# PEER routing scratch: bf16 storage for the key-index table and the one-hot lookup buffer

A Trainium2 kernel in raw Bass, reviewed for correctness before it was run.

## The reference

~~~python
import functools
import jax, jax.numpy as jnp
from jax import lax
import numpy as np
D_MODEL = 1024
BATCH = 1
SEQ = 128
DEPTH = 2
DEC_BATCH = 1
DEC_SEQ = 256
PAST_LEN = 128
GRID_W = 64
CONV_W = D_MODEL
CONV_K = 3
NA_HEADS = 8
NA_HEAD_DIM = D_MODEL // NA_HEADS
NA_WIDTH = NA_HEADS * NA_HEAD_DIM
NA_MAX_ROWS = 8
NA_COLS = 16
COL_BLOCK = 16
COL_BAND = 2 * COL_BLOCK
FNET_GROUPS = 4
FNET_GROUP_DIM = D_MODEL // FNET_GROUPS
FNET_WIDTH = FNET_GROUPS * FNET_GROUP_DIM
N_BRANCH = 3
IN_SPLITS = (CONV_W, 2 * CONV_W, 3 * CONV_W,
             3 * CONV_W + NA_WIDTH, 3 * CONV_W + 2 * NA_WIDTH, 3 * CONV_W + 3 * NA_WIDTH,
             3 * CONV_W + 3 * NA_WIDTH + FNET_WIDTH)
IN_COLS = 3 * CONV_W + 3 * NA_WIDTH + FNET_WIDTH + N_BRANCH * D_MODEL
PEER_HEADS = 8
PEER_KEYS = 128
PEER_EXPERTS = PEER_KEYS * PEER_KEYS
PEER_KEY_DIM = 128
PEER_TOPK = 16
TOKEN_BLOCK = 128
Q_BLOCK = 128
N_MOD = 6
RMS_EPS = 1e-6
NEG_INF = -1e30
kernel_name = 'hybrid_natten_conv_fnet_peer_diffusion_step'
def rmsnorm(x, g):
    xf = x.astype(jnp.float32)
    y = xf * lax.rsqrt(jnp.mean(xf * xf, axis=-1, keepdims=True) + RMS_EPS)
    return (y * g.astype(jnp.float32)).astype(x.dtype)
def modulate(h, shift, scale):
    return h * (1 + scale) + shift
def short_conv(u, w):
    C = u.shape[-1]
    return lax.conv_general_dilated(u, w[:, None, :].astype(u.dtype), window_strides=(1,),
                                    padding=((CONV_K // 2, CONV_K // 2),),
                                    dimension_numbers=('NWC', 'WIO', 'NWC'),
                                    feature_group_count=C)
def fourier_mix(u):
    B, S, _ = u.shape
    ug = u.reshape(B, S, FNET_GROUPS, FNET_GROUP_DIM).astype(jnp.float32)
    f = jnp.fft.fft2(ug, axes=(1, 3), norm='ortho').real
    return f.reshape(B, S, FNET_WIDTH).astype(u.dtype)
def context_attention(q, k, v):
    B, S, H, dh = q.shape
    nb = S // Q_BLOCK
    scale = dh ** -0.5
    kf = k.astype(jnp.float32)
    vf = v.astype(jnp.float32)
    qb = q.astype(jnp.float32).reshape(B, nb, Q_BLOCK, H, dh).transpose(1, 0, 2, 3, 4)
    def one_block(qi):
        s = jnp.einsum('bqhd,bkhd->bhqk', qi, kf) * scale
        p = jax.nn.softmax(s, axis=-1)
        return jnp.einsum('bhqk,bkhd->bqhd', p, vf)
    o = lax.map(one_block, qb)
    return o.transpose(1, 0, 2, 3, 4).reshape(B, S, H * dh).astype(q.dtype)
def neighbourhood_attention(q, k, v, k_ctx, v_ctx, rpb):
    B, S, H, dh = q.shape
    rows = S // GRID_W
    kr = min(NA_MAX_ROWS, rows)
    ncb = GRID_W // COL_BLOCK
    scale = dh ** -0.5
    r = jnp.arange(rows)
    r0 = jnp.clip(r - kr // 2, 0, rows - kr)
    row_idx = r0[:, None] + jnp.arange(kr)
    j = jnp.arange(ncb)
    b0 = jnp.clip(j * COL_BLOCK - COL_BLOCK // 2, 0, GRID_W - COL_BAND)
    col_idx = b0[:, None] + jnp.arange(COL_BAND)
    qcol = j[:, None] * COL_BLOCK + jnp.arange(COL_BLOCK)
    c0 = jnp.clip(qcol - NA_COLS // 2, 0, GRID_W - NA_COLS)
    kcol = col_idx[:, None, :]
    in_win = (kcol >= c0[..., None]) & (kcol < c0[..., None] + NA_COLS)
    dr = row_idx - r[:, None] + (NA_MAX_ROWS - 1)
    dc = jnp.clip(kcol - qcol[..., None] + (NA_COLS - 1), 0, 2 * NA_COLS - 2)
    bias = rpb[:, dr[:, None, None, :, None], dc[None, :, :, None, :]]
    bias = jnp.transpose(bias, (1, 2, 3, 0, 4, 5)).astype(jnp.float32)
    bias = jnp.where(in_win[None, :, :, None, None, :], bias, NEG_INF)
    qg = q.astype(jnp.float32).reshape(B, rows, ncb, COL_BLOCK, H, dh)
    gather = lambda t: t.astype(jnp.float32).reshape(B, rows, GRID_W, H, dh)[
        :, row_idx[:, :, None, None], col_idx[None, None, :, :]]
    kg = gather(k)
    vg = gather(v)
    kc = k_ctx.astype(jnp.float32)
    vc = v_ctx.astype(jnp.float32)
    s_loc = jnp.einsum('brjqhd,brkjchd->brjqhkc', qg, kg) * scale + bias[None]
    s_ctx = jnp.einsum('brjqhd,blhd->brjqhl', qg, kc) * scale
    n_loc = kr * COL_BAND
    s = jnp.concatenate([s_loc.reshape(s_loc.shape[:5] + (n_loc,)), s_ctx], axis=-1)
    p = jax.nn.softmax(s, axis=-1)
    p_loc = p[..., :n_loc].reshape(s_loc.shape)
    p_ctx = p[..., n_loc:]
    o = (jnp.einsum('brjqhkc,brkjchd->brjqhd', p_loc, vg)
         + jnp.einsum('brjqhl,blhd->brjqhd', p_ctx, vc))
    return o.reshape(B, S, H * dh).astype(q.dtype)
def peer_ffn(h, w_pq, sub_keys, peer_u, peer_v):
    B, S, D = h.shape
    T = B * S
    hf = h.reshape(T, D)
    q = (hf @ w_pq).reshape(T, PEER_HEADS, 2, PEER_KEY_DIM)
    s = jnp.einsum('thpd,hpnd->thpn', q.astype(jnp.float32), sub_keys.astype(jnp.float32))
    s1, i1 = lax.top_k(s[:, :, 0], PEER_TOPK)
    s2, i2 = lax.top_k(s[:, :, 1], PEER_TOPK)
    cand_s = (s1[..., :, None] + s2[..., None, :]).reshape(T, PEER_HEADS, PEER_TOPK * PEER_TOPK)
    cand_i = (i1[..., :, None] * PEER_KEYS + i2[..., None, :]).reshape(T, PEER_HEADS, PEER_TOPK * PEER_TOPK)
    top_s, pos = lax.top_k(cand_s, PEER_TOPK)
    e_idx = jnp.take_along_axis(cand_i, pos, axis=-1).reshape(T, PEER_HEADS * PEER_TOPK)
    gate = jax.nn.softmax(top_s, axis=-1).reshape(T, PEER_HEADS * PEER_TOPK)
    nb = T // TOKEN_BLOCK
    HK = PEER_HEADS * PEER_TOPK
    def one_block(args):
        xb, ib, gb = args
        ub = jnp.take(peer_u, ib, axis=0).astype(jnp.float32)
        a = jnp.einsum('tkd,td->tk', ub, xb.astype(jnp.float32))
        a = jax.nn.gelu(a, approximate=False) * gb
        vb = jnp.take(peer_v, ib, axis=0).astype(jnp.float32)
        return jnp.einsum('tk,tkd->td', a, vb).astype(xb.dtype)
    out = lax.map(one_block, (hf.reshape(nb, TOKEN_BLOCK, D),
                              e_idx.reshape(nb, TOKEN_BLOCK, HK),
                              gate.reshape(nb, TOKEN_BLOCK, HK)))
    return out.reshape(B, S, D)
def trunk_layer(x, mod, lp, attend):
    (w_in, conv_w, w_conv_out, w_attn_out, w_four_out, w_o,
     g_mix, g_ffn, w_pq, sub_keys, peer_u, peer_v) = lp
    shift1, scale1, gate1, shift2, scale2, gate2 = mod
    B, S, _ = x.shape
    h = modulate(rmsnorm(x, g_mix), shift1, scale1)
    z = h @ w_in
    cb, cc, cx, q, k, v, f, gl = jnp.split(z, IN_SPLITS, axis=-1)
    y_conv = (cb * short_conv(cc * cx, conv_w)) @ w_conv_out
    q = q.reshape(B, S, NA_HEADS, NA_HEAD_DIM)
    k = k.reshape(B, S, NA_HEADS, NA_HEAD_DIM)
    v = v.reshape(B, S, NA_HEADS, NA_HEAD_DIM)
    y_att = attend(q, k, v) @ w_attn_out
    y_four = fourier_mix(f) @ w_four_out
    g = jax.nn.sigmoid(gl.astype(jnp.float32)).astype(x.dtype).reshape(B, S, N_BRANCH, D_MODEL)
    merged = g[:, :, 0] * y_conv + g[:, :, 1] * y_att + g[:, :, 2] * y_four
    x = x + gate1 * (merged @ w_o)
    h = modulate(rmsnorm(x, g_ffn), shift2, scale2)
    x = x + gate2 * peer_ffn(h, w_pq, sub_keys, peer_u, peer_v)
    return x, k, v
def setup_inputs(seed: int = 0) -> dict:
    key = jax.random.key(seed)
    ks = jax.random.split(key, 24)
    nrm = lambda k, shape, s: jax.random.normal(k, shape, jnp.float32) * s
    L = DEPTH
    return {
        'x_prompt': nrm(ks[0], (BATCH, SEQ, D_MODEL), 1.0),
        'x_sample': nrm(ks[1], (DEC_BATCH, DEC_SEQ, D_MODEL), 1.0),
        'cache_k': nrm(ks[2], (DEC_BATCH, DEPTH, PAST_LEN, NA_HEADS, NA_HEAD_DIM), 1.0),
        'cache_v': nrm(ks[3], (DEC_BATCH, DEPTH, PAST_LEN, NA_HEADS, NA_HEAD_DIM), 1.0),
        'c': nrm(ks[4], (DEC_BATCH, D_MODEL), 1.0),
        'c_ctx': nrm(ks[5], (D_MODEL,), 1.0),
        'w_in': nrm(ks[6], (L, D_MODEL, IN_COLS), D_MODEL ** -0.5),
        'conv_w': nrm(ks[7], (L, CONV_K, CONV_W), CONV_K ** -0.5),
        'w_conv_out': nrm(ks[8], (L, CONV_W, D_MODEL), CONV_W ** -0.5),
        'rpb': nrm(ks[9], (L, NA_HEADS, 2 * NA_MAX_ROWS - 1, 2 * NA_COLS - 1), 0.1),
        'w_attn_out': nrm(ks[10], (L, NA_WIDTH, D_MODEL), NA_WIDTH ** -0.5),
        'w_four_out': nrm(ks[11], (L, FNET_WIDTH, D_MODEL), FNET_WIDTH ** -0.5),
        'w_o': nrm(ks[12], (L, D_MODEL, D_MODEL), D_MODEL ** -0.5),
        'g_mix': 1.0 + nrm(ks[13], (L, D_MODEL), 0.02),
        'g_ffn': 1.0 + nrm(ks[14], (L, D_MODEL), 0.02),
        'w_mod': nrm(ks[15], (L, D_MODEL, N_MOD * D_MODEL), D_MODEL ** -0.5),
        'b_mod': nrm(ks[16], (L, N_MOD * D_MODEL), 0.02),
        'w_pq': nrm(ks[17], (L, D_MODEL, PEER_HEADS * 2 * PEER_KEY_DIM), D_MODEL ** -0.5),
        'sub_keys': nrm(ks[18], (L, PEER_HEADS, 2, PEER_KEYS, PEER_KEY_DIM), PEER_KEY_DIM ** -0.5),
        'peer_u': nrm(ks[19], (L, PEER_EXPERTS, D_MODEL), D_MODEL ** -0.5),
        'peer_v': nrm(ks[20], (L, PEER_EXPERTS, D_MODEL), (PEER_HEADS * PEER_TOPK) ** -0.5),
        'g_final': 1.0 + nrm(ks[21], (D_MODEL,), 0.02),
    }
def reference(x_prompt, x_sample, cache_k, cache_v, c, c_ctx, w_in, conv_w, w_conv_out, rpb,
              w_attn_out, w_four_out, w_o, g_mix, g_ffn, w_mod, b_mod, w_pq, sub_keys,
              peer_u, peer_v, g_final):
    xp = x_prompt
    xs = x_sample
    ctx_k, ctx_v = [], []
    for l in range(DEPTH):
        lp = (w_in[l], conv_w[l], w_conv_out[l], w_attn_out[l], w_four_out[l], w_o[l],
              g_mix[l], g_ffn[l], w_pq[l], sub_keys[l], peer_u[l], peer_v[l])
        mod_ctx = (jax.nn.silu(c_ctx) @ w_mod[l] + b_mod[l]).reshape(N_MOD, 1, 1, D_MODEL)
        mod_lat = (jax.nn.silu(c) @ w_mod[l] + b_mod[l]).reshape(-1, N_MOD, D_MODEL)
        mod_lat = mod_lat.transpose(1, 0, 2)[:, :, None, :]
        xp, k_l, v_l = trunk_layer(xp, mod_ctx, lp, context_attention)
        ctx_k.append(k_l)
        ctx_v.append(v_l)
        attend_lat = functools.partial(neighbourhood_attention, k_ctx=cache_k[:, l],
                                       v_ctx=cache_v[:, l], rpb=rpb[l])
        xs, _, _ = trunk_layer(xs, mod_lat, lp, attend_lat)
    y_prompt = rmsnorm(xp, g_final)
    y_sample = rmsnorm(xs, g_final)
    new_cache_k = jnp.stack(ctx_k, axis=1)
    new_cache_v = jnp.stack(ctx_v, axis=1)
    return (y_prompt, y_sample, new_cache_k, new_cache_v)
_drawn_inputs = setup_inputs
def setup_inputs(seed=0):
    import zlib
    import numpy as np
    out = dict(_drawn_inputs(seed))
    spreads = {}
    factors = {'rpb': 8.0, 'g_ffn': 8.0, 'g_final': 2.706}
    for name, (base, spread) in spreads.items():
        noise = np.random.default_rng([zlib.crc32(name.encode()), seed]).standard_normal(out[name].shape)
        drawn = base * np.exp(spread * noise) if base else spread * noise
        out[name] = __import__('jax').numpy.asarray(drawn.astype(out[name].dtype))
    for name, factor in factors.items():
        out[name] = (out[name] * factor).astype(out[name].dtype)
    return out
~~~

## The kernel before

This version passed the check below.

Parts that the change does not touch are left out, as marked.

~~~python
import concourse.bass as bass
import concourse.mybir as mybir
F32 = mybir.dt.float32
F32R = mybir.dt.float32r
BF16 = mybir.dt.bfloat16
U32 = mybir.dt.uint32
ALU = mybir.AluOpType
ACT = mybir.ActivationFunctionType
AX = mybir.AxisListType
DEPTH = 2
P = 128
D = 1024
KT = D // P
TP, TS = 128, 256
T = TP + TS
TT = T // P
STREAMS = ((0, TP), (TP, T))
HEADS = 8
DH = 128
CTX = 128
GRID_W = 64
WIN = 16
SCALE = DH ** -0.5
KEYS = TS + CTX
SCORES = TP + 2 * KEYS
PH = 8
NK = 128
TOPK = 16
HK = PH * TOPK
WIDE, NARROW = 4, 4
NWIDE = WIDE * TOPK
NCAND = NWIDE + (TOPK - WIDE) * NARROW
assert (WIDE + 1) * (NARROW + 1) > TOPK
EPS = 1e-6
LOWEST = -3.0e38
N_MOD = 6
SHIFT1, SCALE1, GATE1, SHIFT2, SCALE2, GATE2 = range(N_MOD)
FG, FD = 4, 256
SLOTS = 4
OWN_G, NEXT_G = 4 * KT // SLOTS, 2 * KT // SLOTS
MOD_G = OWN_G + NEXT_G
_groups = (("ccx", 2 * KT), ("cb", KT), ("qkvf", 4 * KT), ("gates", 3 * KT),
           ("conv_out", KT), ("attn_out", KT), ("four_out", KT), ("o", KT), ("pq", 2 * PH),
           ("peer", 2 * NK))
FIRST, COUNT, _at = {}, {}, 0
for _name, _panels in _groups:
    FIRST[_name], COUNT[_name] = _at, _panels // SLOTS
    _at += _panels // SLOTS
GROUPS = _at
PROJ = FIRST["peer"]
CHUNKS = 4
CHUNK = NK // CHUNKS
PAIRS = CHUNK // 2
BATCH = 8
PER_PAIR = 3
NB = T // BATCH
LAST_PAIR = NK // 2 - 1
EARLY_G = 1 + TT
EARLY = EARLY_G * SLOTS
PARTS = 3
assert NB == PAIRS * PER_PAIR and EARLY == CHUNK // 2
B_MOD, G_MIX, G_FFN, CONV_W = 0, N_MOD * KT, N_MOD * KT + KT, N_MOD * KT + 2 * KT
VEC = CONV_W + 3 * KT
PAD = T + 4
SEG = ((1, 1 + TP), (3 + TP, 3 + T))
DFT_CH, DFT_P, DFT_S = 0, 2 * 512, 2 * 512 + 2 * TP
DFT = DFT_S + 2 * 2 * TS
def build(nc, panels, mod_panels, x_in, c_in, vecs, g_final, k_cache, v_cache, bias_in, mask_in, dft_in,
          sub_keys, ident_in, iota_in, y_out, new_k, new_v):
    base = 1152
    def place(name, where, cols, dt=F32):
        size = 2 if dt == BF16 else 4
        return nc.alloc_sbuf_tensor_at(name, [P, cols], dt, offset=where), where + size * cols
    raw, o = place("raw", base, SLOTS * D)
    split_hi, o = place("split_hi", o, 2 * D, F32R)
    split_lo, o = place("split_lo", o, 2 * D, F32R)
    h_hi, o = place("h_hi", o, KT * T, F32R)
    h_lo, o = place("h_lo", o, KT * T, F32R)
    x, o = place("x", o, KT * T)
    ident, o = place("ident", o, P)
    iota, o = place("iota", o, P)
    ones, o = place("ones", o, P)
    mask, o = place("mask", o, GRID_W)
    vec, o = place("vec", o, DEPTH * VEC)
    modv, o = place("modv", o, N_MOD * KT * 2)
    gain, o = place("gain", o, 2 * KT * 2)
    gfin, o = place("gfin", o, KT)
    softm, o = place("softm", o, 2 * 16)
    arena = o
    qkvf, o = place("qkvf", arena, 4 * KT * T)
    q, k, v, f = (qkvf[:, i * KT * T:(i + 1) * KT * T] for i in range(4))
    gate01, o = place("gate01", o, 2 * KT * T)
    gate0, gate1 = gate01[:, 0:KT * T], gate01[:, KT * T:2 * KT * T]
    gate2_at = o
    gate2, _ = place("gate2", o, KT * T)
    conv, o = place("conv", o, KT * PAD)
    u_hi, o = place("u_hi", o, KT * T, F32R)
    u_lo, o = place("u_lo", o, KT * T, F32R)
    bias, o = place("bias", o, 2 * 2 * TS)
    kc_at = o
    kc, o = place("kc", o, HEADS * CTX)
    vc, o = place("vc", o, HEADS * DH)
    prob_at = o
    prob, o = place("prob", o, 2 * SCORES)
    prob_t, o = place("prob_t", o, 2 * SCORES)
    dft, o = place("dft", o, DFT)
    silu_c, mixer_end = place("silu_c", o, 2 * D)
    cc_s, o = place("cc_s", prob_at, 2 * T)
    ccx, o = place("ccx", o, 2 * PAD)
    cb_s, o = place("cb_s", o, 2 * T)
    waste, _ = place("waste", o, 2 * D, BF16)
    mod_raw, _ = place("mod_raw", kc_at, 2 * D)
    waste0, _ = place("waste0", gate2_at, SLOTS * D, BF16)
    branch, _ = place("branch", prob_at, SLOTS * T)
    f_hi, o = place("f_hi", arena, KT * T, F32R)
    f_lo, o = place("f_lo", o, KT * T, F32R)
    fy, _ = place("fy", o, 2 * TT * 512)
    sq, o = place("sq", arena + 4 * TT * D, KT * T)
    hf, o = place("hf", o, KT * T)
    ms, o = place("ms", o, T)
    rstd, _ = place("rstd", o, T)
    gates, o = place("gates", arena, 2 * CHUNK * T)
    gates_end = o
    gel, o = place("gel", o, 2 * T)
    act_f, o = place("act_f", o, 2 * T)
    a_hi, o = place("a_hi", o, 2 * T, F32R)
    a_lo, o = place("a_lo", o, 2 * T, F32R)
    hot2, o = place("hot2", o, PER_PAIR * BATCH * P, BF16)
    eq1, o = place("eq1", o, PER_PAIR * BATCH * CHUNK, BF16)
    hot1, o = place("hot1", o, PER_PAIR * BATCH * PARTS * CHUNK, BF16)
    index, o = place("index", o, BATCH * P, BF16)
    route_t, o = place("route_t", o, 2 * T, BF16)
    gate_t, o = place("gate_t", o, PARTS * T, BF16)
    subk, peer_end = place("subk", o, 2 * PH * NK)
    y_nat, _ = place("y_nat", arena, TT * D)
    pq, o = place("pq", arena, SLOTS * T)
    sc, o = place("sc", o, SLOTS * TT * NK)
    sc2, o = place("sc2", o, TT * NK)
    val, o = place("val", o, SLOTS * TT * TOPK)
    idx, o = place("idx", o, SLOTS * TT * TOPK, U32)
    vals, o = place("vals", o, TT * 2 * PH * TOPK)
    idxs, o = place("idxs", o, TT * 2 * PH * TOPK)
    cand, o = place("cand", o, PH * NCAND)
    cand2, o = place("cand2", o, PH * NCAND)
    best, o = place("best", o, HK)
    pos, o = place("pos", o, HK, U32)
    pos_ab, o = place("pos_ab", o, 2 * HK, U32)
    pos_abf, o = place("pos_abf", o, 2 * HK)
    pos_f, o = place("pos_f", o, 2 * HK)
    pos_p, o = place("pos_p", o, HK)
    start, o = place("start", o, HK)
    eq, o = place("eq", o, 2 * HK * TOPK)
    route, o = place("route", o, 3 * HK)
    gsum, o = place("gsum", o, 2 * PH)
    rest, o = place("rest", o, P)
    gel_early, o = place("gel_early", o, EARLY * T)
    assert o <= gates_end and max(mixer_end, peer_end) <= 229344
    bank = [nc.alloc_psum_tensor(f"bank{i}", [P, 512], F32) for i in range(8)]
    sem = nc.alloc_semaphore
    consts_loaded = sem("consts_loaded")
    first_loaded = [sem(f"first_loaded{s}") for s in range(SLOTS)]
    first_used = [sem(f"first_used{s}") for s in range(SLOTS)]
    mod_loaded = [sem(f"mod_loaded{b}") for b in range(2)]
    mod_used = [sem(f"mod_used{b}") for b in range(2)]
    kv_loaded = sem("kv_loaded")
    c_loaded = sem("c_loaded")
    panel_loaded = [sem(f"panel_loaded{s}") for s in range(SLOTS)]
    hi_ready = [sem(f"hi_ready{s}") for s in range(SLOTS)]
    lo_ready = [sem(f"lo_ready{s}") for s in range(SLOTS)]
    panel_used = [sem(f"panel_used{b}") for b in range(2)]
    bank_free = [sem(f"bank_free{s}") for s in range(SLOTS)]
    dft_loaded = sem("dft_loaded")
    sub_loaded = sem("sub_loaded")
    bias_loaded = [sem("bias_loaded0"), sem("bias_loaded1")]
    bias_masked = sem("bias_masked")
    ones_ready = sem("ones_ready")
    c_ready = sem("c_ready")
    squares = sem("squares")
    sums = sem("sums")
    mean_sq = sem("mean_sq")
    root = sem("root")
    hf_ready = sem("hf_ready")
    hhi_ready = sem("hhi_ready")
    hlo_ready = sem("hlo_ready")
    uhi_ready = sem("uhi_ready")
    ulo_ready = sem("ulo_ready")
    vt_ready = sem("vt_ready")
    vt_act = sem("vt_act")
    vt_dve = sem("vt_dve")
    kv_out = sem("kv_out")
    s_ready = sem("s_ready")
    s_read = sem("s_read")
    max_ready = sem("max_ready")
    exp_ready = sem("exp_ready")
    prob_ready = sem("prob_ready")
    pt_ready = sem("pt_ready")
    pt_act = sem("pt_act")
    pt_dve = sem("pt_dve")
    o_ready = sem("o_ready")
    o_hi = sem("o_hi")
    o_lo = sem("o_lo")
    y1_ready = sem("y1_ready")
    y1_act = sem("y1_act")
    y1_dve = sem("y1_dve")
    y2_ready = sem("y2_ready")
    y2_hi = sem("y2_hi")
    y2_lo = sem("y2_lo")
    merged = sem("merged")
    mhi_ready = sem("mhi_ready")
    mlo_ready = sem("mlo_ready")
    keys_done = sem("keys_done")
    sc_ready = sem("sc_ready")
    sc_used = sem("sc_used")
    top_shifted = sem("top_shifted")
    top_exp = sem("top_exp")
    route_ready = sem("route_ready")
    route_tr = sem("route_tr")
    route_done = sem("route_done")
    gate_hi = sem("gate_hi")
    eq_ready = sem("eq_ready")
    hot2_ready = sem("hot2_ready")
    hot1_ready = [sem(f"hot1_ready{r}") for r in range(PER_PAIR)]
    gate_mm = sem("gate_mm")
    gate_copied = sem("gate_copied")
    gelu_ready = sem("gelu_ready")
    act_ready = sem("act_ready")
    ahi_ready = sem("ahi_ready")
    alo_ready = sem("alo_ready")
    y_act = sem("y_act")
    y_dve = sem("y_dve")
    yt_ready = sem("yt_ready")
    x_updated = sem("x_updated")
    out_ready = sem("out_ready")
    out_done = sem("out_done")
    carried = sem("carried")
    dve_seq = sem("dve_seq")
    CONSTS = 6
    class Order:
        def __init__(self):
            self.base, self.n = 0, 0
        def step(self, ins, wait=True, hold=False):
            ins.then_inc(dve_seq, 1)
            self.n += 1
            if wait:
                self.wait()
                if hold:
                    carry(nc.vector)
        def wait(self):
            nc.vector.wait_ge(dve_seq, self.base + self.n)
        def enter(self, i, start, steps):
            saved = self.base, self.n
            self.base, self.n = self.base + self.n + (i - start) * steps, 0
            return saved
        def leave(self, saved, turns, steps):
            assert self.n == steps, f"{self.n} steps in a loop's body, not {steps}"
            self.base, self.n = saved[0], saved[1] + turns * steps
    def col(t, n, width=T):
        return t[:, n * width:(n + 1) * width]
    def ahead(g, s):
        return (g, s + 2) if s < 2 else (g + 1, s - 2)
    def after_use(g, s):
        return 2 * g + s // 2 + 2
    def wait_split(eng, g, s):
        eng.wait_ge(panel_loaded[s], (g + 1) * 16)
        eng.wait_ge(panel_used[s % 2], after_use(g, s) - 1)
    def split_panel_hi(g, s):
        wait_split(nc.scalar, g, s)
        nc.scalar.activation(col(split_hi, s % 2, D), col(raw, s, D), ACT.Copy).then_inc(hi_ready[s], 1)
    def split_panel_lo(eng, g, s):
        wait_split(eng, g, s)
        eng.wait_ge(hi_ready[s], g + 2)
        eng.tensor_tensor(col(split_lo, s % 2, D), col(raw, s, D), col(split_hi, s % 2, D).bitcast(F32),
                          ALU.subtract).then_inc(lo_ready[s], 1)
    def carry(eng):
        eng.sem_inc(carried, 1)
    def wait_stored(eng, l, name):
        for s in range(SLOTS):
            eng.wait_ge(bank_free[s], l * PROJ + FIRST[name] + 1)
    def pairs_of(chunk):
        return (EARLY // 2 if chunk == 0 else chunk * PAIRS,
                LAST_PAIR if chunk == CHUNKS - 1 else (chunk + 1) * PAIRS)
    def plan(i, chunk):
        if chunk == CHUNKS - 1:
            return (None,) * 4
        turn = i - chunk * PAIRS
        if chunk == 0:
            turn = (i - EARLY // 2) * 2
            return (turn, (0, 1)), (turn, (2,)), (turn + 1, (0, 1)), (turn + 1, (2,))
        return None, (turn, (0, 1)), (turn, (2,)), None
    def by_vector(chunk, r):
        return r <= chunk < 2
    def gate_products(eng, l, chunk, turn, r):
        n = (l * CHUNKS + chunk) * NB + turn * PER_PAIR + r
        eng.wait_ge(eq_ready, n + 1)
        eng.wait_ge(gate_mm, n + 1)
        shape = [P, PARTS, CHUNK, BATCH]
        tokens = bass.ds(turn * (PER_PAIR * BATCH) + r * BATCH, BATCH)
        eng.tensor_tensor(col(hot1, r, BATCH * PARTS * CHUNK).rearrange("p (c j t) -> p c j t", c=PARTS, t=BATCH),
                          col(eq1, r, BATCH * CHUNK).rearrange("p (j t) -> p j t", t=BATCH)
                          .unsqueeze(1).broadcast_to(shape),
                          gate_t[:, :].rearrange("p (c t) -> p c t", c=PARTS)[:, :, tokens]
                          .unsqueeze(2).broadcast_to(shape), ALU.mult).then_inc(hot1_ready[r], 1)
    block_cm = nc.Block()
    block = block_cm.__enter__()
    @block.sync
    def _(sp):
        sp.dma_start(silu_c[:, :], c_in.broadcast_to([P, 2 * D])).then_inc(c_loaded, 16)
        for s in range(SLOTS):
            sp.dma_start(col(raw, s, D), mod_panels[s, :, :]).then_inc(first_loaded[s], 16)
        for dst, src in ((x, x_in), (ident, ident_in), (iota, iota_in), (mask, mask_in), (gfin, g_final),
                         (vec, vecs)):
            sp.dma_start(dst[:, :], src).then_inc(consts_loaded, 16)
        with sp.Fori(1, NEXT_G) as i:
            for s in range(SLOTS):
                sp.wait_ge(first_used[s], i)
                sp.dma_start(col(raw, s, D), mod_panels[i * SLOTS + s, :, :]).then_inc(first_loaded[s], 16)
        for s in range(SLOTS):
            sp.wait_ge(first_used[s], NEXT_G)
        def load_panel(g, s):
            sp.wait_ge(hi_ready[s], g + 1)
            sp.wait_ge(lo_ready[s], g + 1)
            sp.dma_start(col(raw, s, D), panels[g * SLOTS + s, :, :]).then_inc(panel_loaded[s], 16)
        with sp.Fori(0, DEPTH) as l:
            mod_from = FIRST["qkvf"] + 1
            with sp.Fori(0, mod_from) as i:
                for s in range(SLOTS):
                    load_panel(l * GROUPS + i, s)
            with sp.Fori(0, MOD_G) as i:
                for s in range(SLOTS):
                    load_panel(l * GROUPS + mod_from + i, s)
                    b, n = s % 2, l * MOD_G + i
                    sp.wait_ge(mod_used[b], n * 2 + s // 2 + 1)
                    sp.dma_start(col(mod_raw, b, D), mod_panels[(n + NEXT_G) * SLOTS + s, :, :]
                                 ).then_inc(mod_loaded[b], 16)
            with sp.Fori(mod_from + MOD_G, GROUPS) as i:
                for s in range(SLOTS):
                    load_panel(l * GROUPS + i, s)
        for part in range(2):
            sp.wait_ge(out_ready, (part + 1) * KT // 2)
            half = slice(part * KT // 2 * T, (part + 1) * KT // 2 * T)
            sp.dma_start(y_out[:, half], hf[:, half]).then_inc(out_done, 16)
        sp.wait_ge(out_done, 2 * 16)
        sp.wait_ge(kv_out, DEPTH * 32)
    @block.tensor
    def _(pe):
        mm = nc.tensor.matmul
        transpose = lambda out, in_: nc.tensor.transpose(out, in_, ident[:, :])
        def panel(g, s, out, rhs_hi, rhs_lo, n, arriving=None):
            pe.wait_ge(hi_ready[s], g + 2)
            pe.wait_ge(lo_ready[s], g + 2)
            for kk in range(KT):
                if arriving:
# ... lines 353 to 380 left out
        with pe.Fori(0, DEPTH) as l:
# ... lines 382 to 500 left out
            with pe.Fori(0, TT) as t:
# ... lines 502 to 504 left out
                for j in range(3):
                    last = transpose(col(bank[4], j, P), col(route, j, HK))
                last.then_inc(route_tr, 1)
            def build_gates(chunk, turn, batches, out):
# ... lines 509 to 908 left out
    def _(dve):
        V = nc.vector
# ... lines 911 to 981 left out
        LAYER_STEPS = 339
        with dve.Fori(0, DEPTH) as l:
# ... lines 984 to 1130 left out
            with dve.Fori(0, COUNT["pq"]) as i:
                steps = SLOTS * TT * 3 + 2
                inner = order.enter(i, 0, steps)
                def rank(s):
                    n = (l * COUNT["pq"] + i) * SLOTS + s
                    dve.wait_ge(sc_ready, n + 1 + 4)
                    carry(dve)
                    vs = [col(val, s * TT + t, TOPK) for t in range(TT)]
                    ix = [col(idx, s * TT + t, TOPK) for t in range(TT)]
                    ss = [col(col(sc, s), t, NK) for t in range(TT)]
                    s2 = [col(sc2, t, NK) for t in range(TT)]
# ... lines 1142 to 1153 left out
                dve.wait_ge(sc_used, (l * COUNT["pq"] + i + 1) * SLOTS + 4)
                for dst, src in ((vals, val), (idxs, idx)):
                    out = dst[:, :].rearrange("p (t h r) -> p h t r", t=TT, r=TOPK)[:, bass.ds(i * SLOTS, SLOTS), :, :]
                    order.step(V.tensor_copy(out, src[:, :].rearrange("p (h t r) -> p h t r", h=SLOTS, r=TOPK)))
                order.leave(inner, COUNT["pq"], steps)
            with dve.Fori(0, TT) as t:
                steps = 49
                inner = order.enter(t, 0, steps)
                width = 2 * PH * TOPK
                vt = vals[:, bass.ds(t * width, width)].rearrange("p (h c r) -> p h c r", h=PH, c=2)
                it = idxs[:, bass.ds(t * width, width)].rearrange("p (h c r) -> p h c r", h=PH, c=2)
                grid = [P, PH, TOPK, TOPK]
                sums_of = cand[:, :].rearrange("p (h n) -> p h n", h=PH)
                for (c0, c1), (a0, a1), nb in (((0, NWIDE), (0, WIDE), TOPK), ((NWIDE, NCAND), (WIDE, TOPK), NARROW)):
                    part = [P, PH, a1 - a0, nb]
                    order.step(V.tensor_tensor(sums_of[:, :, c0:c1].rearrange("p h (a b) -> p h a b", b=nb),
                                               vt[:, :, 0, a0:a1].unsqueeze(3).broadcast_to(part),
# ... lines 1171 to 1173 left out
                for r in range(2):
                    src = cand if r == 0 else cand2
                    for h in range(PH):
                        order.step(V.max(col(best, h, TOPK)[:, 8 * r:8 * r + 8], col(src, h, n2)), wait=(h == PH - 1), hold=True)
                    for h in range(PH):
                        b8, c = col(best, h, TOPK)[:, 8 * r:8 * r + 8], col(src, h, n2)
                        ins = V.max_index(col(pos, h, TOPK)[:, 8 * r:8 * r + 8], b8, c)
                        if r == 0:
                            ins = V.match_replace(col(cand2, h, n2), b8, c, LOWEST)
                        order.step(ins, wait=(h == PH - 1), hold=True)
                b3 = best[:, :].rearrange("p (h r) -> p h r", h=PH)
                order.step(V.tensor_copy(gsum[:, 0:PH], b3[:, :, 0]))
                V.tensor_tensor(b3, b3, gsum[:, 0:PH].unsqueeze(2).broadcast_to([P, PH, TOPK]),
                                ALU.subtract).then_inc(top_shifted, 1)
                V.tensor_scalar(pos_ab[:, 0:HK], pos[:, :], 4, None, ALU.logical_shift_right)
                order.step(V.tensor_scalar(pos_ab[:, HK:2 * HK], pos[:, :], 2, None, ALU.logical_shift_right))
                V.tensor_copy(pos_p[:, :], pos[:, :])
                order.step(V.tensor_copy(pos_abf[:, :], pos_ab[:, :]))
                at_a, at_b = pos_f[:, 0:HK], pos_f[:, HK:2 * HK]
                narrow_from = float(NWIDE - WIDE * NARROW)
                order.step(V.scalar_tensor_tensor(at_a, pos_abf[:, HK:2 * HK], -narrow_from / NARROW,
                                                  pos_abf[:, 0:HK], ALU.add, ALU.max))
                order.step(V.tensor_scalar(start[:, :], at_a, float(NARROW), narrow_from, ALU.mult, ALU.add))
                order.step(V.scalar_tensor_tensor(start[:, :], at_a, float(TOPK), start[:, :], ALU.mult, ALU.min))
                order.step(V.tensor_tensor(at_b, pos_p[:, :], start[:, :], ALU.subtract))
                eq3 = [col(eq, c, HK * TOPK).rearrange("p (n j) -> p n j", j=TOPK) for c in range(2)]
                for c in range(2):
                    order.step(V.tensor_tensor(eq3[c], col(pos_f, c, HK).unsqueeze(2).broadcast_to([P, HK, TOPK]),
                                               iota[:, 0:TOPK].unsqueeze(1).broadcast_to([P, HK, TOPK]),
                                               ALU.is_equal), wait=(c == 1))
                for c in range(2):
                    e4 = col(eq, c, HK * TOPK).rearrange("p (h k j) -> p h k j", h=PH, k=TOPK)
                    order.step(V.tensor_tensor(e4, e4, it[:, :, c, :].unsqueeze(2).broadcast_to(grid), ALU.mult),
                               wait=(c == 1))
                dve.wait_ge(route_tr, l * TT + t + 1)
                for c in range(2):
                    V.tensor_reduce(col(route, c, HK), eq3[c], AX.X, ALU.add)
                dve.wait_ge(top_exp, l * TT + t + 1)
                order.step(V.tensor_reduce(gsum[:, 0:PH], b3, AX.X, ALU.add))
                order.step(V.reciprocal(gsum[:, PH:2 * PH], gsum[:, 0:PH]))
                V.tensor_tensor(col(route, 2, HK).rearrange("p (h r) -> p h r", h=PH), b3,
                                gsum[:, PH:2 * PH].unsqueeze(2).broadcast_to([P, PH, TOPK]),
                                ALU.mult).then_inc(route_ready, 1)
                dve.wait_ge(gate_hi, l * TT + t + 1)
# ... lines 1218 to 1305 left out
def kernel(**inputs):
# ... lines 1307 to 1367 left out
    ins = {
# ... lines 1369 to 1378 left out
        "dft_in": tables,
        "sub_keys": a["sub_keys"].transpose(0, 4, 1, 2, 3).reshape(DEPTH, P, 2 * PH * NK),
        "ident_in": np.eye(P, dtype=np.float32),
        "iota_in": np.tile(np.arange(P, dtype=np.float32), (P, 1)),
# ... lines 1383 to 1386 left out
    aps = {name: nc.dram_tensor(name, value.shape, _mybir.dt.float32, kind="ExternalInput").ap()
           for name, value in ins.items()}
    aps |= {name: nc.dram_tensor(name, shape, _mybir.dt.float32, kind="ExternalOutput").ap()
# ... lines 1390 to 1396 left out
~~~

## The change

The PEER routing step turns top-k positions into key indices with a one-hot compare, a multiply by the index table and a reduce. This version holds the index table `idxs` and the one-hot buffer `eq` in bf16 instead of fp32. Their values are 0, 1 or key numbers below 128, which bf16 holds exactly. The vector engine then moves half the bytes, the multiply can run on 16-bit operands, and the scratch takes less of the arena.

~~~diff
--- before.py
+++ after.py
@@ -138,9 +138,9 @@
     sc2, o = place("sc2", o, TT * NK)
     val, o = place("val", o, SLOTS * TT * TOPK)
     idx, o = place("idx", o, SLOTS * TT * TOPK, U32)
     vals, o = place("vals", o, TT * 2 * PH * TOPK)
-    idxs, o = place("idxs", o, TT * 2 * PH * TOPK)
+    idxs, o = place("idxs", o, TT * 2 * PH * TOPK, BF16)
     cand, o = place("cand", o, PH * NCAND)
     cand2, o = place("cand2", o, PH * NCAND)
     best, o = place("best", o, HK)
     pos, o = place("pos", o, HK, U32)
@@ -148,9 +148,9 @@
     pos_abf, o = place("pos_abf", o, 2 * HK)
     pos_f, o = place("pos_f", o, 2 * HK)
     pos_p, o = place("pos_p", o, HK)
     start, o = place("start", o, HK)
-    eq, o = place("eq", o, 2 * HK * TOPK)
+    eq, o = place("eq", o, 2 * HK * TOPK, BF16)
     route, o = place("route", o, 3 * HK)
     gsum, o = place("gsum", o, 2 * PH)
     rest, o = place("rest", o, P)
     gel_early, o = place("gel_early", o, EARLY * T)
~~~

## The check

The check is the build for the chip, then a run in the instruction-level simulator with its race detector on. The run must end, and the outputs must be finite and agree with the reference within bounds. The ways it can end:

A. it passes
B. a data race: two accesses to the same memory (SBUF, PSUM or DRAM) that nothing orders, a PSUM bank conflict among them
C. a semaphore race: a wait that different increments can meet, or an increment or clear that is not ordered with a wait and can change what the wait sees
D. deadlock or hang: instructions wait on each other for ever, whether the build finds the cycle, the simulator stops, or the run times out
E. NaN or inf turns up in an output or on the way
F. wrong values: finite, but they differ from the reference by more than the check allows
G. a read of memory that was never written or still holds another tile's data, or an access out of bounds
H. the build refuses the kernel: no space, an operand or instruction that the hardware rules do not allow, or a check of the builder such as low-precision accumulation
I. the chip stops the program with an error

## The review, before the run

**Numerics and dtypes.** `idxs` receives U32 key numbers 0..127 through `V.tensor_copy`; bf16 is exact for integers up to 256. `eq` holds 0 or 1, then 0..127 after the in-place `ALU.mult`. The reduce has one nonzero term in 16 and writes `route`, which is still F32, so there is no low-precision accumulation. The compare still reads fp32 `pos_f` and `iota`. The Trainium skill's "VectorE: DVE Perf Modes" page says compute is fp32 internally. Safe.

**Shapes and order.** `col`, `rearrange` and `bass.ds(t * width, width)` count elements, and `place` knows that BF16 takes 2 bytes. No instruction is added or removed, so `steps = 49`, `LAYER_STEPS` and all semaphore counts stand. Mixed fp32/bf16 operands are legal, and offsets stay aligned. Safe.

**Layout.** `place` is a bump allocator, so two smaller buffers move everything behind them. These buffers alias `gates`, which also starts at `arena`. In fp32 words from `arena`:

- `pq` 0, `sc` 1536, `sc2` 3072, `val` 3456, `idx` 3648, `vals` 3840, `idxs` 4608.
- Before: `cand` 5376, `best` 7168, `eq` 8448..12544, `route` 12544, `gsum` 12928, `rest` 12944, `gel_early` 13072..19216.
- After: `idxs` saves 384 words and `eq` saves 2048. `cand` is at 4992, `eq` 8064..10112, `route` 10112, `gsum` 10496, `rest` 10512, `gel_early` 10640..16784.

`gates` is `2 * CHUNK * T` = 24576 words, two chunk buffers of 12288. The code that picks a half is not shown. The old version passed with `gel_early` wholly in words 12288..24576, so chunk 0 must use the lower half.

**`gel_early` against chunk 0's gates.** `gel_early` holds GELU results for the first `EARLY` = 16 key rows, computed while routing runs. They are multiplied by chunk 0's gates later, so they must survive the build of those gates. Gates are built in batches of 8 tokens over all 32 key rows (`shape = [P, PARTS, CHUNK, BATCH]`). A full key row exists only after all `NB` = 48 batches have been copied out.

`gel_early` now begins 1648 words below 12288. With key-major gates, those words are chunk 0's row 27 from token 272 and rows 28..31. On the `gel_early` side they are rows 0..3 and 112 tokens of row 4. Copying chunk 0's gates replaces those GELU values with unrelated, mostly zero gate weights. The only guard, `assert o <= gates_end`, checks the far end and still holds. The result is finite: about 4.3 of 128 expert rows contribute wrongly in both layers. That is roughly 3% of a token's selected experts, or near 18% of the PEER output in RMS. `g_ffn` is scaled by 8, so this branch is not negligible.

**Would the race detector speak first?** The affected GELUs belong to early groups 0 and 1 of `EARLY_G` = 4. TensorE should have to see their banks drained before later groups reuse them, and its gate products come after that. The PSUM copies follow `gate_mm`, and readers of complete gate rows follow the copies. The bad overwrite is therefore probably ordered on both sides, leaving only a value error. The hidden waits leave some room for a race.

**Other moved buffers.** `route`, `gsum` and `rest` are now in the lower half too. Their last uses feed the route transposes and `gate_t`, which precede the first gate products, so they are dead by then. `cand` and `eq` overlap `sq`, `hf`, `ms` and `rstd`, which are dead once `h_hi` and `h_lo` exist. The part of `gel_early` in the upper half meets chunk 1's gates under the same order as before. Nothing new is read before it is written.

The least trusted place is `gel_early, o = place("gel_early", o, EARLY * T)`: its safety depended on the sizes of the buffers before it.

A 6%, B 11%, C 1%, D 1%, E 1%, F 77%, G 1%, H 2%, I 0%.

Forecast: F

## The result

The version read memory that it had not written, or went out of bounds.

~~~text
RuntimeError: Attempt to read data for sbuf tensor gel_early_124 (id: 81) accessed memory that's potentially conflicting with
  - gates_91 (line 73, 
~~~

## The repair

A later version passed the same check. Against the failing version:

~~~diff
--- before.py
+++ after.py
@@ -147,19 +147,19 @@
     pos_ab, o = place("pos_ab", o, 2 * HK, U32)
     pos_abf, o = place("pos_abf", o, 2 * HK)
     pos_f, o = place("pos_f", o, 2 * HK)
     pos_p, o = place("pos_p", o, HK)
     start, o = place("start", o, HK)
     eq, o = place("eq", o, 2 * HK * TOPK, BF16)
     route, o = place("route", o, 3 * HK)
     gsum, o = place("gsum", o, 2 * PH)
     rest, o = place("rest", o, P)
-    gel_early, o = place("gel_early", o, EARLY * T)
+    gel_early, o = place("gel_early", max(o, arena + 4 * CHUNK * T), EARLY * T)
     assert o <= gates_end and max(mixer_end, peer_end) <= 229344
     bank = [nc.alloc_psum_tensor(f"bank{i}", [P, 512], F32) for i in range(8)]
     sem = nc.alloc_semaphore
     consts_loaded = sem("consts_loaded")
     first_loaded = [sem(f"first_loaded{s}") for s in range(SLOTS)]
     first_used = [sem(f"first_used{s}") for s in range(SLOTS)]
     mod_loaded = [sem(f"mod_loaded{b}") for b in range(2)]
     mod_used = [sem(f"mod_used{b}") for b in range(2)]
     kv_loaded = sem("kv_loaded")
~~~

## Why

**The fault.** The two lines that the change edits are harmless in themselves. They shorten two entries in a bump allocator, and `gel_early, o = place("gel_early", o, EARLY * T)` takes whatever offset is left.

`gates, o = place("gates", arena, 2 * CHUNK * T)` starts at the same `arena`. It covers 24576 fp32 words per partition, two chunk buffers of `CHUNK * T` = 12288 words. The boundary between them is word 12288.

| in words from `arena` | before | failing version |
|---|---|---|
| `idxs` | 4608..5376 | 4608..4992 |
| `eq` | 8448..12544 | 8064..10112 |
| `route`, `gsum`, `rest` | 12544..13072 | 10112..10640 |
| `gel_early` | 13072..19216 | 10640..16784 |

`idxs` gives back 384 words and `eq` 2048, so `gel_early` slides down by 2432. It used to begin 784 words above the boundary, and only the sizes of the buffers in front of it put it there. It now begins 1648 words below the boundary. If each row holds T = 384 words, that is its rows 0 to 3 and 112 words of row 4. `assert o <= gates_end` bounds only the far end and still holds.

**How the message comes about.** `gel_early` holds values for the first `EARLY` = 16 keys. `pairs_of` starts chunk 0 at pair `EARLY // 2`, so the earlier pairs are served from `gel_early`. Chunk 0's gates must be complete before those values can be multiplied by them. Copying the gates into the lower half therefore writes the shared words after the early values and before their use. The simulator then refuses the use: `gel_early_124 (id: 81) accessed memory that's potentially conflicting with`, and it names `gates_91`. Line 73 is the `return` line of `place`, where every such buffer is allocated. It identifies no writing instruction.

The gate copies and the writes and reads of `gel_early` are in lines left out. Their order and chunk 0's use of the lower half are inferred. The earlier version passed with `gel_early` wholly in the upper half, and the repair puts it back there.

**The repair.** One line removes the fault: `place("gel_early", max(o, arena + 4 * CHUNK * T), EARLY * T)`. `4 * CHUNK * T` is 49152 bytes, or 12288 words, so the buffer occupies words 12288 to 18432. It no longer shares a byte with the lower chunk buffer, and it ends below 24576, so the assert still holds.

This is a cure and does not merely silence the check. The overlap with the lower chunk buffer is gone, and the requirement is now written in the code. `max` keeps `gel_early` behind the scratch if the scratch grows again.

The repair leaves `idxs` and `eq` in BF16, and that version passed. The narrower dtype, its rounding and the operand rules therefore have nothing to do with the failure. No semaphore, step count or instruction changes either. Words 10640 to 12288 become an unused gap in the routing scratch.

**Not settled.** The message is cut off after its first conflicting tensor. It does not give the layer, the byte range or the reading instruction. What values the run would have produced had the read been allowed is not run.

## On a chip

Very likely harmful: `gel_early` really shares 1648 words per partition with the lower chunk buffer of `gates`, so the gate copies would replace live GELU values and the multiply would use wrong finite numbers without any error. This rests on the addresses in the code, on the inferred order of the hidden gate copies and on the simulator's message; no chip run is shown.

## The review in hindsight

The review found the cause and chose another letter. Its table of offsets was decisive: `gel_early` at 10640, 1648 words below 12288, guarded only by `assert o <= gates_end`. It also inferred, without the hidden copies, that chunk 0 uses the lower half, which the repair supports.

The step that went wrong is the last clause of "The bad overwrite is therefore probably ordered on both sides, leaving only a value error." Nothing shown contradicts the ordering. For this overwrite the review asked only whether the race detector would speak before the comparison of values. It assumed that an ordered read of overwritten bytes would go through. The simulator also tracks which tensor owns the bytes, and here it refused a read through `gel_early` of bytes that belong to `gates`.

The closing remark "Nothing new is read before it is written" tested only for memory that was never written. By the review's own account, the first rows of `gel_early` had last been written through `gates`, a separately allocated tensor at overlapping addresses. That fact already pointed to a refused read. G received 1%, although the mechanism described was exactly that case.

## What to carry to other kernels

When a buffer inside a bump-allocated arena shrinks or grows, recompute the offset of every buffer behind it and compare each with every other tensor placed over the same arena. An assert on the end of the arena does not protect a buffer that must also stay above an inner boundary; write that boundary into its placement. When one named tensor overwrites live bytes of another, expect this simulator to refuse the later read even if semaphores order it, before any values are compared.
